# A change to a kernel

A Trainium2 kernel in raw Bass. Each change is traced through the code before it is run; then its result is given, and at the end why.

## The inputs

From the reference program:

~~~python
D_MODEL = 1024
BATCH = 1
SEQ = 512
DEPTH = 1
N_HEADS = 8
HEAD_DIM = 64
ATTN_WIDTH = N_HEADS * HEAD_DIM
KV_LATENT = 128
IDX_HEADS = 4
IDX_DIM = 32
TOPK_MAX = 256
Q_BLOCK = 128
ATTN_SCALE = HEAD_DIM ** -0.5
IDX_W_SCALE = (IDX_HEADS ** -0.5) * (IDX_DIM ** -0.5)
POOL_WINDOWS = (2, 4, 8, 16)
POOL_GROUPS = 4
POOL_GROUP_DIM = 128
POOL_WIDTH = POOL_GROUPS * POOL_GROUP_DIM
N_EXPERTS = 32
TOP_K = 4
D_FF = D_MODEL // 2
MOE_BLOCK = 512
SWIGLU_LIMIT = 7.0
SWIGLU_ALPHA = 1.702
RMS_EPS = 1e-6
COL_WIDTHS = (ATTN_WIDTH, KV_LATENT, IDX_HEADS * IDX_DIM, IDX_DIM, IDX_HEADS, POOL_WIDTH, D_MODEL, D_MODEL)
IN_WIDTH = sum(COL_WIDTHS)
SPLIT_OFFSETS = tuple(int(v) for v in np.cumsum(COL_WIDTHS)[:-1])
kernel_name = 'hybrid_dsa_pool_moe_adaln'
_drawn_inputs = setup_inputs
def setup_inputs(seed: int = 0) -> dict:
    key = jax.random.key(seed)
    ks = jax.random.split(key, 24)
    f32 = jnp.float32
    nrm = lambda k, shp, s: jax.random.normal(k, shp, f32) * s
    D = D_MODEL
    return {
        'x': nrm(ks[0], (BATCH, SEQ, D), 1.0),
        'c': nrm(ks[1], (BATCH, D), 1.0),
        'norm1_g': 1.0 + nrm(ks[2], (DEPTH, D), 0.05),
        'norm2_g': 1.0 + nrm(ks[3], (DEPTH, D), 0.05),
        'w_ada': nrm(ks[4], (DEPTH, D, 6 * D), 0.5 * D ** -0.5),
        'b_ada': nrm(ks[5], (DEPTH, 6 * D), 0.02),
        'w_in': nrm(ks[6], (DEPTH, D, IN_WIDTH), D ** -0.5),
        'kv_norm_g': 1.0 + nrm(ks[7], (DEPTH, KV_LATENT), 0.05),
        'w_uk': nrm(ks[8], (DEPTH, KV_LATENT, N_HEADS, HEAD_DIM), HEAD_DIM ** -0.5),
        'w_uv': nrm(ks[9], (DEPTH, KV_LATENT, N_HEADS, HEAD_DIM), KV_LATENT ** -0.5),
        'w_pool': nrm(ks[10], (DEPTH, POOL_GROUPS, POOL_GROUP_DIM, POOL_GROUP_DIM), POOL_GROUP_DIM ** -0.5),
        'pool_scale': 1.0 + nrm(ks[11], (DEPTH, POOL_WIDTH), 0.1),
        'w_a_up': nrm(ks[12], (DEPTH, ATTN_WIDTH, D), ATTN_WIDTH ** -0.5),
        'w_b_up': nrm(ks[13], (DEPTH, POOL_WIDTH, D), POOL_WIDTH ** -0.5),
        'w_out': nrm(ks[14], (DEPTH, D, D), D ** -0.5),
        'w_router': nrm(ks[15], (DEPTH, D, N_EXPERTS), D ** -0.5),
        'b_router': nrm(ks[16], (DEPTH, N_EXPERTS), 0.01),
        'w_gu': nrm(ks[17], (DEPTH, N_EXPERTS, D, 2 * D_FF), D ** -0.5),
        'b_gu': nrm(ks[18], (DEPTH, N_EXPERTS, 2 * D_FF), 0.02),
        'w_down': nrm(ks[19], (DEPTH, N_EXPERTS, D_FF, D), D_FF ** -0.5),
        'b_down': nrm(ks[20], (DEPTH, N_EXPERTS, D), 0.02),
        'final_g': 1.0 + nrm(ks[21], (D,), 0.05),
    }
def setup_inputs(seed=0):
    import zlib
    import numpy as np
    out = dict(_drawn_inputs(seed))
    spreads = {}
    factors = {'norm1_g': 2.991,
     'kv_norm_g': 4.879,
     'b_router': 11.006,
     'b_gu': 8.0,
     'b_down': 23.288,
     'norm2_g': 2.769}
    for name, (base, spread) in spreads.items():
        noise = np.random.default_rng([zlib.crc32(name.encode()), seed]).standard_normal(out[name].shape)
        drawn = base * np.exp(spread * noise) if base else spread * noise
        out[name] = __import__('jax').numpy.asarray(drawn.astype(out[name].dtype))
    for name, factor in factors.items():
        out[name] = (out[name] * factor).astype(out[name].dtype)
    return out
~~~

## The kernel

This version passes the check below. Parts that the changes do not touch are left out, as marked.

~~~python
# ... lines 1 to 3 stand in the diff
from concourse.alu_op_type import AluOpType as ALU
F32 = mybir.dt.float32
BF16 = mybir.dt.bfloat16
F32R = mybir.dt.float32r
U32 = mybir.dt.uint32
ACT = mybir.ActivationFunctionType
AX = mybir.AxisListType
P = 128
T, D = 512, 1024
C = T // P
KD = D // P
H, HD = 8, 64
# ... lines 16 to 22 left out
NE, TOPK, DFF = 32, 4, 512
KF = DFF // P
LIMIT, ALPHA, EPS = 7.0, 1.702, 1e-6
# ... lines 26 to 35 left out
HIDDEN = -1e30
NOWHERE = 4096.0
# ... lines 38 to 46 stand in the diff
    ctx = ExitStack()
    with ctx:
        def sb(name, shape, dt=F32):
            return ctx.enter_context(nc.sbuf_tensor(name, shape, dt))
        def sem(name):
            return ctx.enter_context(nc.semaphore(name))
        h2_dram = nc.dram_tensor("h2_rows", (T, HX), F32).ap()
# ... lines 54 to 56 left out
        mix = sb("mix", [P, 4096])
# ... lines 58 to 80 left out
        wr = sb("wr", [P, KD, NE])
# ... lines 82 to 84 left out
        nm1 = sb("nm1", [P, C])
        mask = sb("mask", [P, C, NE])
# ... lines 87 to 93 stand in the diff
        cmax = sb("cmax", [P, 1])
# ... lines 95 to 99 left out
        ps = ctx.enter_context(nc.psum_tensor("ps", [P, 8, CH], F32))
# ... lines 101 to 104 left out
        parts.enter_context(nc.sbuf_tensor("parts_gap", [P, 4096], F32))
        h_lo = parts.enter_context(nc.sbuf_tensor("h_lo", [P, KD, T], F32R))
        parts.close()
        X = sb("X", [P, C, D])
        ring3 = sb("ring3", [P, 4096])
        ring = [ring012[:, 0, :], ring012[:, 1, :], ring012[:, 2, :], ring3[:, :]]
        early = ExitStack()
        hT = early.enter_context(nc.sbuf_tensor("hT", [P, KD, T], F32))
        area_b = early.enter_context(nc.sbuf_tensor("area_b", [P, 4096], F32))
# ... lines 114 to 121 stand in the diff
        qT = area_b[:, 2048:4096].rearrange("p (g t) -> p g t", g=PG)
        dT = qT
        h2 = area_a[:, :].rearrange("p (c d) -> p c d", c=C)
# ... lines 125 to 132 left out
        A2b = attn[:, 1024:2048]
        sh2b = attn[:, 2048:3072]
# ... lines 135 to 150 left out
        ss3, rstd3, ss4, rstd4 = (col[:, 32 + 4 * i:36 + 4 * i] for i in range(4))
# ... lines 152 to 155 left out
        OHE = 4
# ... lines 157 to 160 left out
        braw = T3[0:3 * NE, 0:2, :].rearrange("p a t -> p (a t)")
        bres = uvp[0:3 * NE, :, :].rearrange("p a t -> p (a t)")
# ... lines 163 to 169 stand in the diff
        actT = attn[:, 1536:1536 + KF * slots].rearrange("p (k s) -> p k s", k=KF)
# ... lines 171 to 194 left out
        before = [None if n < FR else max(m for m in range(n) if slot_of[m] == slot_of[n])
                  for n in range(len(PIECES))]
# ... lines 197 to 239 left out
        for ch in range(C):
# ... lines 241 to 249 left out
        def bank(kind, i=0):
            return ps[:, number[kind, i] % 8, :]
        piece_in = [sem(f"piece_in{i}") for i in range(4)]
# ... lines 253 to 263 left out
        uk_in, uv_in, pool_in, wr_in, bg_in = (sem("uk_in"), sem("uv_in"), sem("pool_in"),
                                               sem("wr_in"), sem("bg_in"))
        brow_in, row_out, rows_in, g2_in = sem("brow_in"), sem("row_out"), sem("rows_in"), sem("g2_in")
        h2_out, wt_out, zero_out = sem("h2_out"), sem("wt_out"), sem("zero_out")
# ... lines 268 to 276 left out
        ss3_ok, h2_ok = sem("ss3_ok"), sem("h2_ok")
        nm_ok, ex_ok, wt_ok = sem("nm_ok"), sem("ex_ok"), sem("wt_ok")
        iug_ok, ius_ok, wc_ok = sem("iug_ok"), sem("ius_ok"), sem("wc_ok")
        pool_steps, dve_steps = sem("pool_steps"), sem("dve_steps")
        up_ok, prod_ok = sem("up_ok"), sem("prod_ok")
        mask_ok, oh_ok, oh_used, idx_ok = sem("mask_ok"), sem("oh_ok"), sem("oh_used"), sem("idx_ok")
        b3_ok = sem("b3_ok")
# ... lines 284 to 294 stand in the diff
        ov_tx, ov_xt, ov_gu, ov_gt, ov_th, ov_av = (sem("ov_" + n) for n in
                                                    ("tx", "xt", "gu", "gt", "th", "av"))
        ov_ta, ov_at, ov_dn, ov_y, ov_add = (sem("ov_" + n) for n in ("ta", "at", "dn", "y", "add"))
        ov_rk, ov_i1, ov_up, ov_wc = (sem("ov_" + n) for n in ("rk", "i1", "up", "wc"))
# ... lines 299 to 303 left out
        def rows(dram):
            return dram.rearrange("(c p) d -> p c d", p=P)
# ... lines 306 to 320 stand in the diff
        BLOCKS = [(kind, m) for kind, count in (("q", 4), ("pool", PG), ("gb", KD), ("ga", KD)) for m in range(count)]
        block_no = {kb: n for n, kb in enumerate(BLOCKS)}
# ... lines 323 to 344 left out
        def turned(b):
            return ps[:, b, :].rearrange("p (k s) -> p k s", k=4)[:, :, 0:slots]
        block = ctx.enter_context(nc.Block())
        @block.sync
        def _(sp):
# ... lines 350 to 354 left out
            def used(n):
                kind, i, _ = PIECES[n]
                if kind == "a":
                    sp.wait_ge(acc_ok, i + 1)
                elif kind in ("wb", "wa"):
                    sp.wait_ge(u_lo_ok, KD if kind == "wb" else 2 * KD)
                elif kind in ("q", "pool", "gb", "ga"):
                    sp.wait_ge(b_lo_ok, block_no[LAST_JOB[kind, i]] + 1)
                else:
                    sp.wait_ge(job_done, number[LAST_JOB[kind, i]] + 1)
            for n, (kind, i, src) in enumerate(PIECES):
                if n >= FR:
                    used(before[n])
                sp.dma_start(piece(kind, i), src).then_inc(piece_in[slot_of[n]], 16)
# ... lines 369 to 400 stand in the diff
                load_rest(i * 2, 0)
# ... lines 402 to 404 left out
            sp.wait_ge(job_done, number["rout", C - 1] + 1)
            sp.dma_start(bdn, b_down[0].rearrange("e (a n) -> e a n", a=2)).then_inc(bd_in, 16)
            sp.dma_start(fgb, spread(final_g)).then_inc(fg_in, 16)
            most = sp.value_load(cmaxi[0:1, 0:1], min_val=0, max_val=T)
            with sp.If(most > slots):
# ... lines 410 to 417 stand in the diff
            for ch in range(C):
                sp.wait_ge(res_ok, ch + 1)
                sp.dma_start(rows(out[0])[:, ch, :], res[:, ch, :]).then_inc(out_done, 16)
            sp.wait_ge(out_done, 16 * C)
        @block.gpsimd
        def _(pool):
            chain = [0]
            def link(ins):
                chain[0] += 1
                ins.then_inc(pool_chain, 1)
                pool.wait_ge(pool_chain, chain[0])
# ... lines 429 to 465 left out
            for h in range(H):
                at = HD * (h % 2)
# ... lines 468 to 480 left out
            for g, w in enumerate(WINDOWS):
# ... lines 482 to 486 left out
                while span < w:
                    dst = win[:, n % 2, :]
# ... lines 489 to 494 left out
                nc.gpsimd.tensor_tensor(dT[:, g, :], dT[:, g, :], apad[:, g, PAD:PAD + T],
                                        ALU.subtract).then_inc(d_ok, 1)
# ... lines 497 to 504 left out
            pool.wait_ge(job_done, number["V", C - 1] + 1)
# ... lines 506 to 511 stand in the diff
            link(nc.gpsimd.tensor_copy(b3[2 * NE:3 * NE, :], bres[2 * NE:3 * NE, :]))
            link(nc.gpsimd.tensor_tensor(braw[2 * NE:3 * NE, :], bres[2 * NE:3 * NE, :],
                                         b3[2 * NE:3 * NE, :], ALU.subtract))
            nc.gpsimd.tensor_copy(b3[2 * NE:3 * NE, :], braw[2 * NE:3 * NE, :]).then_inc(b3_ok, 1)
# ... lines 516 to 521 left out
            pool.wait_ge(by_vec, emptied[number["row", 11]])
# ... lines 523 to 527 left out
            pool.dma_start(sh2b, spread(ada_dram[1])).then_inc(rows_in, 16)
            pool.dma_start(A2b, spread(ada_dram[2])).then_inc(rows_in, 16)
# ... lines 530 to 532 left out
            for ch in range(C):
                pool.wait_ge(h2_ok, ch + 1)
                pool.dma_start(rows(h2_dram)[:, ch, 0:D], h2[:, ch, :]).then_inc(h2_out, 16)
# ... lines 536 to 542 stand in the diff
                                        in_offset=bass.IndirectOffsetOnAxis(ap=iug[0:slots, b:b + 1], axis=0),
                                        bounds_check=last_row, oob_is_err=False).then_inc(done, 16)
            def scatter(b, which, done):
                pool.indirect_dma_start(out=y_dram, in_=Y[0:slots, b, :], in_offset=None,
                                        out_offset=bass.IndirectOffsetOnAxis(ap=which, axis=0),
                                        bounds_check=last_row, oob_is_err=False,
                                        compute_op=ALU.add).then_inc(done, 16)
            pool.wait_ge(h2_out, 16 * C)
            pool.wait_ge(wt_out, 16)
# ... lines 552 to 602 left out
        def _(act):
            chain = [0]
            def link(ins):
                chain[0] += 1
                ins.then_inc(act_chain, 1)
                act.wait_ge(act_chain, chain[0])
# ... lines 609 to 619 left out
            for ch in range(C):
                nc.scalar.activation(xn[:, ch, :], X[:, ch, :], ACT.Copy,
                                     scale=rstd[:, ch:ch + 1]).then_inc(xn_ok, 1)
# ... lines 623 to 688 left out
            for g in range(NGR):
# ... lines 690 to 709 left out
                if g == 0:
                    for i in range(PG):
                        nc.scalar.activation(zT[:, i, :], job("z", i), ACT.Copy,
                                             scale=svT[:, 24 + i:25 + i]).then_inc(by_act, 1)
# ... lines 714 to 725 left out
            for m in range(KD):
                src = job("ga", m)
                if m >= 2:
                    act.wait_ge(by_vec, emptied[number["A", m - 2]])
# ... lines 730 to 743 stand in the diff
                buffer_free(act, ("merged", k))
                nc.scalar.activation(merged_part(k, 0), mT[:, k, :], ACT.Copy)
                nc.scalar.activation(w_out_part(k, 0), piece("wo", 0)[:, k, :], ACT.Copy).then_inc(o_hi_ok, 1)
            def h2T_copy(ch):
                for half in range(2):
                    nc.scalar.activation(h2T[:, 4 * half:4 * half + 4, ch * P:(ch + 1) * P],
                                         job("h2T", 2 * ch + half).rearrange("p (k t) -> p k t", k=4),
                                         ACT.Copy).then_inc(by_act, 1)
            def logits(ch):
                act.wait_ge(wr_in, 32)
# ... lines 754 to 768 left out
            for ch in range(C):
# ... lines 770 to 776 stand in the diff
            def rows_high(e):
# ... lines 778 to 817 stand in the diff
                    with act.Fori(0, NE) as e:
# ... lines 819 to 826 stand in the diff
            act.wait_ge(ss_ok, 1)
# ... lines 828 to 834 left out
        def _(dve):
            chain = [0]
            def link(ins):
                chain[0] += 1
                ins.then_inc(dve_chain, 1)
                dve.wait_ge(dve_chain, chain[0])
# ... lines 841 to 931 left out
            def ada_rows(j):
                r, half = (j - 4) // 2, (j - 4) % 2
                row = small[32 * r:32 * r + 1, 1536 * half:1536 * half + CH]
                v.tensor_tensor(row, job("row", j)[32 * r:32 * r + 1, :], row, ALU.add).then_inc(by_vec, 1)
# ... lines 936 to 955 left out
            def up_low(kind, m):
                dve.wait_ge(u_hi_ok, (KD if kind == "A" else 0) + m + 1)
                at = buffer_of((kind, m))
# ... lines 959 to 1010 left out
            for m in range(KD):
# ... lines 1012 to 1021 left out
                v.tensor_tensor(mT[:, m, :], mT[:, m, :], t, ALU.add).then_inc(by_vec, 1)
                if m < KD - 2:
                    up_low("A", m + 1)
            for k in range(1, KD):
# ... lines 1026 to 1043 stand in the diff
                t = relu[:, ch % 2, :]
                link(v.scalar_tensor_tensor(out=t, in0=b_, scalar=0.5, in1=g1b[:, sl], op0=ALU.mult,
                                            op1=ALU.mult))
                v.tensor_tensor(X[:, ch, sl], X[:, ch, sl], t, ALU.add).then_inc(by_vec, 1)
# ... lines 1048 to 1061 left out
            v.tensor_scalar(nm1[:, :], m8[:, :, 0], -1.0, None, ALU.mult).then_inc(nm_ok, 1)
# ... lines 1063 to 1069 left out
            def token_softmax():
                dve.wait_ge(ex_ok, C)
                link(v.tensor_tensor(wts[:, :, :], ex[:, :, :], mask[:, :, :], ALU.mult))
                link(v.reduce_sum(sm[:, 0, :], wts[:, :, :], axis=AX.X))
# ... lines 1074 to 1081 stand in the diff
                                        scalar=1.0, in1=mask[:, :, :], op0=ALU.add, op1=ALU.mult))
            v.tensor_copy(cmaxi[:, :], cmax[:, :])
            v.tensor_scalar(rankm[:, :, :], rankm[:, :, :], -1.0, None, ALU.add).then_inc(by_vec, 1)
            dve.wait_ge(by_vec, emptied[number["rank", 0]])
            def rows_low(e):
                dve.wait_ge(xh_ok, e + 1)
                for half in range(2):
# ... lines 1089 to 1097 stand in the diff
                link(v.tensor_scalar(ixa[:, 1, lo:lo + n], b_[:, :, 0], float(P), None, ALU.mult))
                link(v.tensor_tensor(ixa[:, 1, lo:lo + n], b_[:, :, 1], ixa[:, 1, lo:lo + n], ALU.add))
                return v.tensor_tensor(idx[:, lo:lo + n], ixa[:, 0, lo:lo + n], ixa[:, 1, lo:lo + n], ALU.add)
            for g in range(NE // OHE):
# ... lines 1102 to 1110 left out
                if g == 1:
# ... lines 1112 to 1124 stand in the diff
                dve.wait_ge(dn_done, e + 1)
                dve.wait_ge(wc_ok, e + 1)
                if reused:
                    dve.wait_ge(y_added, e * 16 - 16)
                for half in range(2):
                    sl = slice(half * CH, (half + 1) * CH)
                    last = v.scalar_tensor_tensor(out=Y[0:slots, b, sl], in0=ps[0:slots, 2 + half, :],
# ... lines 1132 to 1170 stand in the diff
                with dve.Fori(0, OVER) as r:
                    v.tensor_scalar(rankm[:, :, :], rankm[:, :, :], -float(slots), None, ALU.add).then_inc(ov_rk, 1)
                    dve.wait_ge(ov_rk, r + 1)
                    dve.sem_inc(dve_steps, 1)
                    with dve.Fori(0, NE) as e:
# ... lines 1176 to 1184 left out
                        v.tensor_scalar(ixa[:, 1, 0:1], b_[:, 0:1], float(P), None, ALU.mult).then_inc(ov_i1, 1)
                        dve.wait_ge(ov_i1, n * 2 + 1)
# ... lines 1187 to 1203 stand in the diff
                            sl = slice(half * CH, (half + 1) * CH)
                            last = v.scalar_tensor_tensor(out=Y[0:slots, 0, sl], in0=ps[0:slots, 2 + half, :],
# ... lines 1206 to 1230 left out
        def _(pe):
            mm = nc.tensor.matmul
# ... lines 1233 to 1252 left out
            for i in range(8):
# ... lines 1254 to 1256 left out
                for k in range(4):
                    at = (4 * half + k) * P
# ... lines 1259 to 1361 left out
            def branch(kind, m):
# ... lines 1363 to 1365 left out
                at = buffer_of((kind, m))
# ... lines 1367 to 1378 left out
            def h2_turn(ch):
                pe.wait_ge(h2_ok, ch + 1)
                for half in range(2):
                    b_ = start("h2T", 2 * ch + half)
                    for k in range(4):
                        at = (4 * half + k) * P
# ... lines 1385 to 1427 left out
            def turn_rows(b, done):
# ... lines 1429 to 1431 left out
                last.then_inc(done, 1)
            def biases(e, half):
# ... lines 1434 to 1453 stand in the diff
                for e in range(g * OHE, (g + 1) * OHE):
                    b_ = bank("ix", min(g, 1))
                    at = 3 * (e if g == 0 else e - OHE)
# ... lines 1457 to 1465 left out
            pe.wait_ge(xg_in[0], 16)
# ... lines 1467 to 1476 stand in the diff
                for k in range(KF):
                    last = nc.tensor.transpose(ps[:, 6, k * P:k * P + slots], av[:, k * P:(k + 1) * P],
                                               ident[0:slots, 0:slots])
                last.then_inc(done, 1)
            def down(w, done):
                for half in range(2):
                    for k in range(KF):
# ... lines 1484 to 1504 stand in the diff
            expert(1, 1, 0)
# ... lines 1506 to 1509 left out
            pe.wait_ge(wt_ok, 1)
            for ch in range(C):
# ... lines 1512 to 1521 stand in the diff
                    with pe.Fori(0, NE) as e:
# ... lines 1523 to 1527 left out
                        pe.wait_ge(ov_xg, n * 16 + 16)
# ... lines 1529 to 1536 stand in the diff
                        down(down_w[0], ov_dn)
# ... lines 1538 to 1564 left out
~~~

## The check

Each version is built for the chip and then run in the instruction-level simulator with its race detector on. The run must end, and the outputs must be finite and agree with the reference within bounds. A version can fail by a data race, a semaphore race, a deadlock, NaN or inf, wrong values, a read of memory that it has not written, or a refusal by the build. The simulator fills memory that was never written with NaN and refuses most reads of bytes that still belong to an earlier tile.

## Change 1, to the kernel above

~~~diff
--- before.py
+++ after.py
@@ -1,3 +1,4 @@
+import math
 from contextlib import ExitStack
 import concourse.bass as bass
 from concourse import mybir
@@ -38,9 +39,11 @@
 SLOTS = 96
 HX = D + NE
 CH = 512
-GK = 2
-GP = KD // GK
+HK = KD // 2
+KFR = 2
 NG = 4
+SEQ = KD + KFR
+SIG_MAX = 1.0 / (1.0 + math.exp(-ALPHA * LIMIT))
 def trunk(nc, x, c, norm1_g, norm2_g, w_ada, b_ada, w_in, kv_norm_g, w_uk, w_uv, w_pool, pool_scale,
           w_a_up, w_b_up, w_out, w_router, b_router, w_gu, b_gu, w_down, b_down, final_g, out,
           slots=SLOTS):
@@ -87,7 +90,6 @@
         maskh = sb("maskh", [P, C, NE], BF16)
         sm = sb("sm", [P, 2, C])
         wts = sb("wts", [P, C, NE])
-        wth = sb("wth", [P, C, NE])
         rankm = sb("rankm", [P, C, NE])
         ixa = sb("ixa", [P, 2, NE])
         idx = sb("idx", [P, NE], U32)
@@ -114,8 +116,9 @@
         area_a = early.enter_context(nc.sbuf_tensor("area_a", [P, 4096], F32))
         early.close()
         late = sb("late", [P, 4, T])
-        xhl = sb("xhl", [P, 2, KD, P], F32R)[:, :, :, 0:slots]
-        whl = sb("whl", [P, NG, 2, GK, CH], F32R)
+        xhl = sb("xhl", [P, 2, KD, slots], F32R)
+        ahl = sb("ahl", [P, 2, KFR, slots], F32R)
+        whl = sb("whl", [P, NG, 2, D], F32R)
         q_latT = hT
         xn = area_a[:, :].rearrange("p (c d) -> p c d", c=C)
         zT = area_b[:, 0:2048].rearrange("p (g t) -> p g t", g=PG)
@@ -163,7 +166,6 @@
         XG = apad[:, :, :].rearrange("p g t -> p (g t)").rearrange("p (b d) -> p b d", b=2)
         xgT = mix[:, 0:KD * slots].rearrange("p (k s) -> p k s", k=KD)
         Y = mix[:, 1024:3072].rearrange("p (b d) -> p b d", b=2)
-        gt = mix[0:slots, 3072:3584]
         up1 = mix[0:slots, 3584:4096]
         th = attn[0:slots, 512:1024]
         av = attn[0:slots, 1024:1536]
@@ -284,11 +286,12 @@
         act_chain, dve_chain, pool_chain = sem("act_chain"), sem("dve_chain"), sem("pool_chain")
         xg_in = [sem("xg_in0"), sem("xg_in1")]
         tx_done = sem("tx_done")
-        gt_ok, th_ok, av_ok = sem("gt_ok"), sem("th_ok"), sem("av_ok")
+        th_ok, av_ok = sem("th_ok"), sem("av_ok")
         hi_ok, lo_ok = sem("hi_ok"), sem("lo_ok")
         granule_used = sem("granule_used")
         xh_ok, xl_ok = sem("xh_ok"), sem("xl_ok")
         ta_done, actT_ok, dn_done, y_ok = sem("ta_done"), sem("actT_ok"), sem("dn_done"), sem("y_ok")
+        ah_ok, al_ok = sem("ah_ok"), sem("al_ok")
         y_added = sem("y_added")
         ov_go, ov_w, ov_oh, ov_ix, ov_idx, ov_xg = (sem("ov_" + n) for n in
                                                     ("go", "w", "oh", "ix", "idx", "xg"))
@@ -306,15 +309,25 @@
         def spread(row, n=D):
             return row.rearrange("(o n) -> o n", o=1).broadcast_to([P, n])
         def expert_pieces(e):
-            gu = w_gu[0, bass.ds(e, 1), :, :].rearrange("a (k p) n -> p (a k) n", p=P)
-            dn = w_down[0, bass.ds(e, 1), :, :].rearrange("a (k p) n -> p (a k) n", p=P)
-            return gu[:, :, 0:DFF], gu[:, :, DFF:2 * DFF], dn
+            gu = w_gu[0, bass.ds(e, 1), :, :].rearrange("a (p k) n -> p (a k n)", k=KD)
+            dn = w_down[0, bass.ds(e, 1), :, :].rearrange("a (p k) n -> p (a k n)", k=KF)
+            return gu[:, 0:HK * D], gu[:, HK * D:KD * D], dn
         SG, SU, SD = FR - 1, slot_of[NFP - 3], (slot_of[NFP - 2], slot_of[NFP - 1])
-        gate_w, up_w = (ring[s].rearrange("p (k n) -> p k n", k=KD) for s in (SG, SU))
+        gu_w = [ring[s].rearrange("p (k n) -> p k n", k=HK) for s in (SG, SU)]
         down_w = [ring[s].rearrange("p (k n) -> p k n", k=KF) for s in SD]
         front_of = [slot_of.count(s) for s in range(FR)]
         def came(eng, slot, n):
             eng.wait_ge(piece_in[slot], n * 16 + 16 * (front_of[slot] + 1))
+        def up_at(e, i):
+            return i if isinstance(e, int) and e == 0 else e * SEQ - KFR + i
+        def down_at(e, i):
+            return e * SEQ + SEQ - KFR + KD + i
+        def buffer_at(parity, i, down=False):
+            return ((2 + parity) * SEQ + (SEQ - KFR + KD if down else -KFR) + i) % NG
+        def up_buffer(e, parity, i):
+            return i % NG if isinstance(e, int) and e == 0 else buffer_at(parity, i)
+        def gu_part(i):
+            return gu_w[i // HK][:, i % HK, :]
         def front_came(eng, kind, i=0):
             n = place[kind, i]
             eng.wait_ge(piece_in[slot_of[n]], 16 * (slot_of[:n + 1].count(slot_of[n])))
@@ -369,32 +382,32 @@
                 if n == 3:
                     sp.dma_start(kvgb[:, :], spread(kv_norm_g[0], LAT)).then_inc(kvg_in, 16)
                 if n == 5:
-                    sp.dma_start(wr[:, :, :], w_router[0].rearrange("(k p) n -> p k n", p=P)).then_inc(wr_in, 16)
+                    sp.dma_start(wr[:, :, :], w_router[0].rearrange("(p k) n -> p k n", k=KD)).then_inc(wr_in, 16)
                     sp.dma_start(br[:, :], b_router[0].rearrange("(e o) -> e o", o=1)).then_inc(wr_in, 16)
             sp.wait_ge(job_done, number["ga", KD - 1] + 1)
             for ch in range(C):
                 sp.dma_start(X[:, ch, :], rows(x[0])[:, ch, :]).then_inc(x_back[ch], 16)
             srcs = expert_pieces(0)
-            for j, slot, dst in ((1, SU, up_w), (0, SG, gate_w), (2, SD[0], down_w[0])):
+            for j, slot, dst in ((1, SU, ring[SU]), (0, SG, ring[SG]), (2, SD[0], ring[SD[0]])):
                 if j:
                     used(NFP - 4 + j)
                 else:
                     sp.wait_ge(job_done, number["out", 2 * C - 2] + 1)
                 sp.dma_start(dst, srcs[j]).then_inc(piece_in[slot], 16)
             def load_gate(e):
-                sp.wait_ge(lo_ok, e * 2 * GP - GP)
-                sp.dma_start(gate_w, expert_pieces(e)[0]).then_inc(piece_in[SG], 16)
+                sp.wait_ge(lo_ok, up_at(e - 1, HK))
+                sp.dma_start(ring[SG], expert_pieces(e)[0]).then_inc(piece_in[SG], 16)
             def load_rest(e, b, first=False, last=False):
                 if first:
                     used(NFP - 1)
-                    sp.dma_start(down_w[b], expert_pieces(e)[2]).then_inc(piece_in[SD[b]], 16)
-                sp.wait_ge(lo_ok, e * 2 * GP)
-                sp.dma_start(up_w, expert_pieces(e)[1]).then_inc(piece_in[SU], 16)
+                    sp.dma_start(ring[SD[b]], expert_pieces(e)[2]).then_inc(piece_in[SD[b]], 16)
+                sp.wait_ge(lo_ok, up_at(e - 1, KD))
+                sp.dma_start(ring[SU], expert_pieces(e)[1]).then_inc(piece_in[SU], 16)
                 if not last:
                     load_gate(e + 1)
                 if not first:
                     sp.wait_ge(dn_done, e - 1)
-                    sp.dma_start(down_w[b], expert_pieces(e)[2]).then_inc(piece_in[SD[b]], 16)
+                    sp.dma_start(ring[SD[b]], expert_pieces(e)[2]).then_inc(piece_in[SD[b]], 16)
             load_gate(1)
             load_rest(1, 1, first=True)
             with sp.Fori(1, NE // 2 - 1) as i:
@@ -410,8 +423,8 @@
                 with sp.Fori(0, OVER) as r:
                     with sp.Fori(0, NE) as e:
                         sp.wait_ge(ov_go, r * NE + e + 1)
-                        for d_, s_ in zip((gate_w, up_w, down_w[0]), expert_pieces(e)):
-                            sp.dma_start(d_, s_).then_inc(ov_w, 16)
+                        for slot, s_ in zip((SG, SU, SD[0]), expert_pieces(e)):
+                            sp.dma_start(ring[slot], s_).then_inc(ov_w, 16)
             sp.wait_ge(moe_done, 1)
             for ch in range(C):
                 sp.dma_start(Yin[:, ch, :], rows(y_dram)[:, ch, :]).then_inc(y_in[ch], 16)
@@ -506,6 +519,7 @@
             for part in range(3):
                 pool.dma_start(braw[part * NE:(part + 1) * NE, :], b_gu[0]).then_inc(bg_in, 16)
             pool.wait_ge(bg_in, 48)
+            link(nc.gpsimd.tensor_scalar(braw[:, DFF:2 * DFF], braw[:, DFF:2 * DFF], 1.0, 0.0, ALU.add, ALU.add))
             link(nc.gpsimd.tensor_copy(b3, braw))
             link(nc.gpsimd.tensor_tensor(bres, braw, b3, ALU.subtract))
             nc.gpsimd.tensor_copy(b3[NE:2 * NE, :], bres[NE:2 * NE, :])
@@ -536,7 +550,7 @@
             pool.wait_ge(ss3_ok, C)
             pool.dma_start(g2b, spread(ada_dram[3])).then_inc(g2_in, 16)
             pool.wait_ge(wt_ok, 1)
-            pool.dma_start(rows(h2_dram)[:, :, D:HX], wth[:, :, :]).then_inc(wt_out, 16)
+            pool.dma_start(rows(h2_dram)[:, :, D:HX], wts[:, :, :]).then_inc(wt_out, 16)
             last_row = pool.to_reg(T - 1)
             def gather(b, done):
                 pool.indirect_dma_start(out=XG[0:slots, b, :], out_offset=None, in_=h2_dram,
@@ -730,14 +744,19 @@
                 nc.scalar.activation(relu[:, m % 2, :], src, ACT.Tanh, scale=0.5).then_inc(by_act, 1)
                 up_high("A", m)
                 block_high(block_no["ga", m] + 2)
-            def weights_high(e, up, first=False):
-                came(act, SU if up else SG, e)
-                w = up_w if up else gate_w
-                for j in range(GP):
-                    if not first:
-                        act.wait_ge(granule_used, e * 2 * GP + (up * GP + j - NG + 1))
-                    nc.scalar.activation(whl[:, j % NG, 0, :, :], w[:, j * GK:(j + 1) * GK, :],
-                                         ACT.Copy).then_inc(hi_ok, 1)
+            def hi_part(n, buf, part):
+                if not isinstance(n, int) or n >= NG:
+                    act.wait_ge(granule_used, n - NG + 1)
+                nc.scalar.activation(whl[:, buf, 0, :], part, ACT.Copy).then_inc(hi_ok, 1)
+            def up_high_parts(e, parity, lo, hi):
+                for i in range(lo, hi):
+                    if i % HK == 0:
+                        came(act, SU if i else SG, e)
+                    hi_part(up_at(e, i), up_buffer(e, parity, i), gu_part(i))
+            def down_high_parts(e, parity, half_e):
+                came(act, SD[parity], half_e)
+                for i in range(KFR):
+                    hi_part(down_at(e, i), buffer_at(parity, i, down=True), down_w[parity][:, i, :])
             for k in range(KD):
                 front_came(act, "wo", 0)
                 act.wait_ge(by_vec, emptied[number["A", k]])
@@ -770,7 +789,7 @@
                 nc.scalar.activation(ex[:, ch, :], lg[:, ch, 0:NE], ACT.Exp, bias=nm1[:, ch:ch + 1]).then_inc(ex_ok, 1)
             act.wait_ge(h2_out, 16 * C)
             act.wait_ge(zero_out, 16 * 8)
-            weights_high(0, 0, first=True)
+            up_high_parts(0, 0, 0, HK)
             def xgT_copy(ok):
                 nc.scalar.activation(xgT[:, 0:4, :], turned(4), ACT.Copy)
                 nc.scalar.activation(xgT[:, 4:8, :], turned(5), ACT.Copy).then_inc(ok, 1)
@@ -778,40 +797,46 @@
                 act.wait_ge(tx_done, e + 1)
                 nc.scalar.activation(xhl[:, 0, 0:4, :], turned(4), ACT.Copy)
                 nc.scalar.activation(xhl[:, 0, 4:8, :], turned(5), ACT.Copy).then_inc(xh_ok, 1)
-            def tanh_gate(e):
-                act.wait_ge(gt_ok, e + 1)
-                nc.scalar.activation(th, gt, ACT.Tanh, scale=0.5 * ALPHA).then_inc(th_ok, 1)
+            def gate_sigmoid(e):
+                act.wait_ge(granule_used, up_at(e, KD))
+                nc.scalar.activation(th, ps[0:slots, 0, :], ACT.Sigmoid, scale=ALPHA).then_inc(th_ok, 1)
             def token_weights(e, b):
                 nc.scalar.activation(WC[0:slots, b:b + 1], XG[0:slots, b, bass.ds(e + D, 1)], ACT.Copy).then_inc(wc_ok, 1)
             def actT_copy(e):
                 act.wait_ge(ta_done, e + 1)
-                nc.scalar.activation(actT[:, :, :], turned(6), ACT.Copy).then_inc(actT_ok, 1)
-            def expert(e, b, last=False):
-                weights_high(e, 1)
-                tanh_gate(e)
+                nc.scalar.activation(ahl[:, 0, :, :], turned(6)[:, 0:KFR, :], ACT.Copy).then_inc(ah_ok, 1)
+                nc.scalar.activation(actT[:, KFR:KF, :], turned(6)[:, KFR:KF, :], ACT.Copy).then_inc(actT_ok, 1)
+            def expert(e, b, half_e, last=False):
+                up_high_parts(e, b, HK, KD)
+                down_high_parts(e - 1, 1 - b, half_e + b - 1)
                 if not last:
-                    weights_high(e + 1, 0)
+                    up_high_parts(e + 1, 1 - b, 0, 2)
+                gate_sigmoid(e)
+                if not last:
                     rows_high(e + 1)
+                    up_high_parts(e + 1, 1 - b, 2, HK)
                 actT_copy(e)
                 if not last:
                     act.wait_ge(y_ok, e)
                     token_weights(e + 1, 1 - b)
             rows_high(0)
             token_weights(0, 0)
-            weights_high(0, 1)
-            tanh_gate(0)
-            weights_high(1, 0)
+            up_high_parts(0, 0, HK, KD)
+            up_high_parts(1, 1, 0, 2)
+            gate_sigmoid(0)
             rows_high(1)
             token_weights(1, 1)
+            up_high_parts(1, 1, 2, HK)
             actT_copy(0)
-            expert(1, 1)
-            expert(2, 0)
+            expert(1, 1, 0)
+            expert(2, 0, 1)
             with act.Fori(1, NE // 2 - 1) as i:
-                expert(i * 2 + 1, 1)
-                expert(i * 2 + 2, 0)
+                expert(i * 2 + 1, 1, i)
+                expert(i * 2 + 2, 0, i + 1)
             act.wait_ge(wtT_done, 1)
             nc.scalar.activation(wtT, ps[0:NE, 7, :], ACT.Copy).then_inc(wtT_ok, 1)
-            expert(NE - 1, 1, last=True)
+            expert(NE - 1, 1, NE // 2 - 1, last=True)
+            down_high_parts(NE - 1, 1, NE // 2 - 1)
             most = act.value_load(cmaxi[0:1, 0:1], min_val=0, max_val=T)
             with act.If(most > slots):
                 with act.Fori(0, OVER) as r:
@@ -819,8 +844,8 @@
                         n = r * NE + e
                         act.wait_ge(ov_tx, n + 1)
                         xgT_copy(ov_xt)
-                        act.wait_ge(ov_gt, n + 1)
-                        nc.scalar.activation(th, gt, ACT.Tanh, scale=0.5 * ALPHA).then_inc(ov_th, 1)
+                        act.wait_ge(ov_gu, n * 2 + 1)
+                        nc.scalar.activation(th, ps[0:slots, 0, :], ACT.Sigmoid, scale=ALPHA).then_inc(ov_th, 1)
                         act.wait_ge(ov_ta, n + 1)
                         nc.scalar.activation(actT[:, :, :], turned(6), ACT.Copy).then_inc(ov_at, 1)
                         nc.scalar.activation(WC[0:slots, 0:1], XG[0:slots, 0, bass.ds(e + D, 1)], ACT.Copy).then_inc(ov_wc, 1)
@@ -1026,18 +1051,24 @@
                 merged_low(k)
             dve.wait_ge(rows_in, 64)
             link(v.scalar_tensor_tensor(out=A2b, in0=A2b, scalar=1.0, in1=n2b, op0=ALU.add, op1=ALU.mult))
-            def weights_low(e, up, granules=range(GP)):
-                w = up_w if up else gate_w
-                for j in granules:
-                    dve.wait_ge(hi_ok, e * 2 * GP + (up * GP + j + 1))
-                    v.tensor_tensor(whl[:, j % NG, 1, :, :], w[:, j * GK:(j + 1) * GK, :], whl[:, j % NG, 0, :, :],
-                                    ALU.subtract).then_inc(lo_ok, 1)
+            def lo_part(n, buf, part):
+                dve.wait_ge(hi_ok, n + 1)
+                v.tensor_tensor(whl[:, buf, 1, :], part, whl[:, buf, 0, :], ALU.subtract).then_inc(lo_ok, 1)
+            def up_low_parts(e, parity, lo, hi):
+                for i in range(lo, hi):
+                    lo_part(up_at(e, i), up_buffer(e, parity, i), gu_part(i))
+            def down_low_parts(e, parity):
+                for i in range(KFR):
+                    lo_part(down_at(e, i), buffer_at(parity, i, down=True), down_w[parity][:, i, :])
+            def by_k(row):
+                return row.rearrange("p (q k) -> p k q", k=KD)
             def h2_rows(ch):
                 dve.wait_ge(ss3_ok, ch + 1)
                 link(v.reciprocal(rstd3[:, ch:ch + 1], ss3[:, ch:ch + 1]))
-                link(v.scalar_tensor_tensor(out=h2[:, ch, :], in0=X[:, ch, :], scalar=rstd3[:, ch:ch + 1],
-                                            in1=A2b, op0=ALU.mult, op1=ALU.mult))
-                v.tensor_tensor(h2[:, ch, :], h2[:, ch, :], sh2b, ALU.add).then_inc(h2_ok, 1)
+                rows_ = h2[:, ch, :].rearrange("p (k q) -> p k q", k=KD)
+                link(v.scalar_tensor_tensor(out=rows_, in0=by_k(X[:, ch, :]), scalar=rstd3[:, ch:ch + 1],
+                                            in1=by_k(A2b), op0=ALU.mult, op1=ALU.mult))
+                v.tensor_tensor(rows_, rows_, by_k(sh2b), ALU.add).then_inc(h2_ok, 1)
             def x1_half(ch, half):
                 b_ = job("out", 2 * ch + half)
                 sl = slice(half * CH, (half + 1) * CH)
@@ -1074,8 +1105,7 @@
                 link(v.reciprocal(sm[:, 1, :], sm[:, 0, :]))
                 for ch in range(C):
                     last = v.tensor_scalar(wts[:, ch, :], wts[:, ch, :], sm[:, 1, ch:ch + 1], None, ALU.mult)
-                link(last)
-                v.tensor_scalar(wth[:, :, :], wts[:, :, :], 0.5, None, ALU.mult).then_inc(wt_ok, 1)
+                last.then_inc(wt_ok, 1)
             b_ = job("rank")
             v.tensor_reduce(cmax[:, :], b_[:, C * NE:(C + 1) * NE], op=ALU.max, axis=AX.X)
             link(v.scalar_tensor_tensor(out=rankm[:, :, :], in0=b_[:, 0:C * NE].rearrange("p (c e) -> p c e", c=C),
@@ -1089,9 +1119,21 @@
                     ks = slice(4 * half, 4 * half + 4)
                     last = v.tensor_tensor(xhl[:, 1, ks, :], turned(4 + half), xhl[:, 0, ks, :], ALU.subtract)
                 last.then_inc(xl_ok, 1)
-            def gate_limit(e):
-                dve.wait_ge(granule_used, e * 2 * GP + GP)
-                v.tensor_scalar(gt, ps[0:slots, 0, :], LIMIT, None, ALU.min).then_inc(gt_ok, 1)
+            def act_low(e):
+                dve.wait_ge(ah_ok, e + 1)
+                v.tensor_tensor(ahl[:, 1, :, :], turned(6)[:, 0:KFR, :], ahl[:, 0, :, :], ALU.subtract).then_inc(al_ok, 1)
+            def by_f(row):
+                return row.rearrange("s (q k) -> s k q", k=KF)
+            def activate(up_done, th_done, gate, prod, done, n):
+                dve.wait_ge(*up_done)
+                v.tensor_scalar(up1, ps[0:slots, 1, :], LIMIT + 1.0, 1.0 - LIMIT, ALU.min, ALU.max).then_inc(gate, 1)
+                dve.wait_ge(gate, n)
+                dve.wait_ge(*th_done)
+                v.scalar_tensor_tensor(out=up1, in0=th, scalar=SIG_MAX, in1=up1, op0=ALU.min,
+                                       op1=ALU.mult).then_inc(prod, 1)
+                dve.wait_ge(prod, n)
+                v.scalar_tensor_tensor(out=av.rearrange("s (k q) -> s k q", k=KF), in0=by_f(ps[0:slots, 0, :]),
+                                       scalar=LIMIT, in1=by_f(up1), op0=ALU.min, op1=ALU.mult).then_inc(done, 1)
             def token_rows(b_, lo, n):
                 b_ = b_[:, 0:3 * n].rearrange("p (e a) -> p e a", a=3)
                 v.tensor_scalar(ixa[:, 0, lo:lo + n], b_[:, :, 2], -NOWHERE, NOWHERE, ALU.mult, ALU.add)
@@ -1112,13 +1154,11 @@
                     dve.wait_ge(oh_used, 1)
                     token_rows(bank("ix", 0), 0, OHE).then_inc(idx_ok, 1)
                 if g == 2:
-                    weights_low(0, 0)
+                    up_low_parts(0, 0, 0, HK)
                 if g == 3:
                     rows_low(0)
                 if g == 5:
-                    weights_low(0, 1)
-                    gate_limit(0)
-            weights_low(1, 0, range(1))
+                    up_low_parts(0, 0, HK, KD)
             dve.wait_ge(oh_used, NE // OHE)
             token_rows(bank("ix", 1), OHE, NE - OHE).then_inc(idx_ok, 1)
             def weighted(e, b, reused=True):
@@ -1132,39 +1172,32 @@
                                                   scalar=WC[0:slots, b:b + 1], in1=g2b[0:slots, sl],
                                                   op0=ALU.mult, op1=ALU.mult)
                 last.then_inc(y_ok, 1)
-            def expert(e, first=False, last=False):
-                if not first:
-                    weights_low(e, 1)
-                    gate_limit(e)
-                    if not last:
-                        weights_low(e + 1, 0)
-                dve.wait_ge(granule_used, e * 2 * GP + 2 * GP)
-                v.tensor_scalar(up1, ps[0:slots, 1, :], LIMIT, -LIMIT, ALU.min, ALU.max).then_inc(up_ok, 1)
-                dve.wait_ge(up_ok, e + 1)
-                v.scalar_tensor_tensor(out=up1, in0=up1, scalar=1.0, in1=gt, op0=ALU.add,
-                                       op1=ALU.mult).then_inc(prod_ok, 1)
-                if not last and not first:
+            def gated(e):
+                activate((granule_used, up_at(e, KD)), (th_ok, e + 1), up_ok, prod_ok, av_ok, e + 1)
+            def expert(e, b, reused=True, last=False):
+                up_low_parts(e, b, HK, KD)
+                down_low_parts(e - 1, 1 - b)
+                if not last:
+                    up_low_parts(e + 1, 1 - b, 0, 2)
+                gated(e)
+                if not last:
                     rows_low(e + 1)
-                dve.wait_ge(prod_ok, e + 1)
-                dve.wait_ge(th_ok, e + 1)
-                v.scalar_tensor_tensor(out=av, in0=th, scalar=1.0, in1=up1, op0=ALU.add,
-                                       op1=ALU.mult).then_inc(av_ok, 1)
-                if first:
-                    rows_low(e + 1)
-                    weights_low(e + 1, 0, range(1, GP))
+                    up_low_parts(e + 1, 1 - b, 2, HK)
+                weighted(e - 1, 1 - b, reused)
+                act_low(e)
             dve.wait_ge(g2_in, 16)
-            expert(0, first=True)
-            expert(1)
-            weighted(0, 0, reused=False)
-            expert(2)
-            weighted(1, 1, reused=False)
+            up_low_parts(1, 1, 0, 2)
+            gated(0)
+            rows_low(1)
+            up_low_parts(1, 1, 2, HK)
+            act_low(0)
+            expert(1, 1, reused=False)
+            expert(2, 0, reused=False)
             with dve.Fori(1, NE // 2 - 1) as i:
-                expert(i * 2 + 1)
-                weighted(i * 2, 0)
-                expert(i * 2 + 2)
-                weighted(i * 2 + 1, 1)
-            expert(NE - 1, last=True)
-            weighted(NE - 2, 0)
+                expert(i * 2 + 1, 1)
+                expert(i * 2 + 2, 0)
+            expert(NE - 1, 1, last=True)
+            down_low_parts(NE - 1, 1)
             weighted(NE - 1, 1)
             most = dve.value_load(cmaxi[0:1, 0:1], min_val=0, max_val=T)
             with dve.If(most > slots):
@@ -1187,17 +1220,7 @@
                         v.tensor_tensor(ixa[:, 1, 0:1], b_[:, 1:2], ixa[:, 1, 0:1], ALU.add).then_inc(ov_i1, 1)
                         dve.wait_ge(ov_i1, n * 2 + 2)
                         v.tensor_tensor(iug[:, 0:1], ixa[:, 0, 0:1], ixa[:, 1, 0:1], ALU.add).then_inc(ov_idx, 1)
-                        dve.wait_ge(ov_gu, n * 2 + 1)
-                        v.tensor_scalar(gt, ps[0:slots, 0, :], LIMIT, None, ALU.min).then_inc(ov_gt, 1)
-                        dve.wait_ge(ov_gu, n * 2 + 2)
-                        v.tensor_scalar(up1, ps[0:slots, 1, :], LIMIT, -LIMIT, ALU.min, ALU.max).then_inc(ov_up, 1)
-                        dve.wait_ge(ov_up, n * 2 + 1)
-                        v.scalar_tensor_tensor(out=up1, in0=up1, scalar=1.0, in1=gt, op0=ALU.add,
-                                               op1=ALU.mult).then_inc(ov_up, 1)
-                        dve.wait_ge(ov_up, n * 2 + 2)
-                        dve.wait_ge(ov_th, n + 1)
-                        v.scalar_tensor_tensor(out=av, in0=th, scalar=1.0, in1=up1, op0=ALU.add,
-                                               op1=ALU.mult).then_inc(ov_av, 1)
+                        activate((ov_gu, n * 2 + 2), (ov_th, n + 1), ov_up, ov_gt, ov_av, n + 1)
                         dve.wait_ge(ov_wc, n + 1)
                         dve.wait_ge(ov_dn, n + 1)
                         for half in range(2):
@@ -1434,20 +1457,24 @@
                 pe.wait_ge(b3_ok, 1)
                 mm(ps[0:slots, half, :], sel3[:, bass.ds(e, 1)].broadcast_to([3 * NE, slots]), b3[:, half * CH:(half + 1) * CH],
                    start=True, stop=False)
-            def up_half(e, half, w, done):
-                biases(e, half)
-                for k in range(KD):
-                    last = mm(ps[0:slots, half, :], xgT[:, k, :], w[:, k, :], start=False, stop=(k == KD - 1))
-                last.then_inc(done, 1)
-            def up_half_parts(e, half):
-                biases(e, half)
-                for j in range(GP):
-                    pe.wait_ge(lo_ok, e * 2 * GP + (half * GP + j + 1))
-                    for q in range(GK):
-                        k = j * GK + q
-                        for a, b in ((0, 0), (0, 1), (1, 0)):
-                            last = mm(ps[0:slots, half, :], xhl[:, a, k, :], whl[:, j % NG, b, q, :], start=False,
-                                      stop=(k == KD - 1 and a == 1))
+            def up_whole(e, done):
+                for half in range(2):
+                    biases(e, half)
+                    for k in range(KD):
+                        last = mm(ps[0:slots, half, :], xgT[:, k, :], gu_part(k)[:, half * CH:(half + 1) * CH], start=False,
+                                  stop=(k == KD - 1))
+                    last.then_inc(done, 1)
+            def up_parts(e, parity, lo, hi):
+                if lo == 0:
+                    for half in range(2):
+                        biases(e, half)
+                for k in range(lo, hi):
+                    pe.wait_ge(lo_ok, up_at(e, k) + 1)
+                    at = up_buffer(e, parity, k)
+                    for a, b in ((0, 0), (0, 1), (1, 0)):
+                        for half in range(2):
+                            last = mm(ps[0:slots, half, :], xhl[:, a, k, :], whl[:, at, b, half * CH:(half + 1) * CH],
+                                      start=False, stop=(k == KD - 1 and a == 1))
                     last.then_inc(granule_used, 1)
             def places(g):
                 pe.wait_ge(oh_ok, g + 1)
@@ -1467,10 +1494,10 @@
             turn_rows(0, tx_done)
             places(3)
             pe.wait_ge(xl_ok, 1)
-            up_half_parts(0, 0)
+            up_parts(0, 0, 0, HK)
             places(4)
             places(5)
-            up_half_parts(0, 1)
+            up_parts(0, 0, HK, KD)
             places(6)
             places(7)
             def turn_act(done):
@@ -1484,21 +1511,34 @@
                         last = mm(ps[0:slots, 2 + half, :], actT[:, k, :], w[:, k, half * CH:(half + 1) * CH],
                                   start=(k == 0), stop=(k == KF - 1))
                 last.then_inc(done, 1)
+            def down_parts(e, parity, half_e):
+                pe.wait_ge(actT_ok, e + 1)
+                pe.wait_ge(al_ok, e + 1)
+                for i in range(KFR):
+                    pe.wait_ge(lo_ok, down_at(e, i) + 1)
+                    at = buffer_at(parity, i, down=True)
+                    for a, b in ((0, 0), (0, 1), (1, 0)):
+                        for half in range(2):
+                            last = mm(ps[0:slots, 2 + half, :], ahl[:, a, i, :], whl[:, at, b, half * CH:(half + 1) * CH],
+                                      start=(i == 0 and a + b == 0), stop=False)
+                    last.then_inc(granule_used, 1)
+                came(pe, SD[parity], half_e)
+                for k in range(KFR, KF):
+                    for half in range(2):
+                        last = mm(ps[0:slots, 2 + half, :], actT[:, k, :], down_w[parity][:, k, half * CH:(half + 1) * CH],
+                                  start=False, stop=(k == KF - 1))
+                last.then_inc(dn_done, 1)
             def expert(e, b, half_e, first=False, last=False):
                 if not first:
                     pe.wait_ge(xl_ok, e + 1)
-                    for half in range(2):
-                        up_half_parts(e, half)
+                    up_parts(e, b, 0, KD)
                 if not last:
                     pe.wait_ge(xg_in[1 - b], (half_e + b) * 16 + 16)
                     turn_rows(1 - b, tx_done)
                 if not first:
-                    pb = 1 - b
-                    came(pe, SD[pb], half_e + b - 1)
-                    pe.wait_ge(actT_ok, e)
                     if not isinstance(e, int) or e > 1:
                         pe.wait_ge(y_ok, e - 1)
-                    down(down_w[pb], dn_done)
+                    down_parts(e - 1, 1 - b, half_e + b - 1)
                 pe.wait_ge(av_ok, e + 1)
                 turn_act(ta_done)
             expert(0, 0, 0, first=True)
@@ -1512,10 +1552,8 @@
                 last = nc.tensor.transpose(ps[0:NE, 7, ch * P:(ch + 1) * P], wts[:, ch, :], ident[:, :])
             last.then_inc(wtT_done, 1)
             expert(NE - 1, 1, NE // 2 - 1, last=True)
-            pe.wait_ge(actT_ok, NE)
             pe.wait_ge(y_ok, NE - 1)
-            came(pe, SD[1], NE // 2 - 1)
-            down(down_w[1], dn_done)
+            down_parts(NE - 1, 1, NE // 2 - 1)
             most = pe.value_load(cmaxi[0:1, 0:1], min_val=0, max_val=T)
             with pe.If(most > slots):
                 with pe.Fori(0, OVER) as r:
@@ -1529,8 +1567,7 @@
                         turn_rows(0, ov_tx)
                         pe.wait_ge(ov_xt, n + 1)
                         pe.wait_ge(ov_w, n * 48 + 48)
-                        for half, w in enumerate((gate_w, up_w)):
-                            up_half(e, half, w, ov_gu)
+                        up_whole(e, ov_gu)
                         pe.wait_ge(ov_av, n + 1)
                         turn_act(ov_ta)
                         pe.wait_ge(ov_at, n + 1)
~~~

### Trace

**Step 1. The diff in order.**
- Constants: GK/GP go; HK=4, KFR=2, SEQ=10 and SIG_MAX come.
- SBUF: `wth` and `gt` removed; `xhl` is cut to `slots`; `ahl` is new; `whl` becomes [P,4,2,1024].
- Semaphores: `gt_ok` out; `ah_ok`, `al_ok` in.
- `expert_pieces`: rows are split `(p k)`; new index helpers `up_at`, `down_at`, `buffer_at`.
- sync: router layout, `lo_ok` thresholds, whole-ring destinations.
- gpsimd: +1 on the up bias; `wts` is stored in place of `wth`.
- ACT: granule copies, sigmoid from bank 0, a split copy of bank 6.
- DVE: lo parts, permuted h2 rows, `activate`, `act_low`.
- PE: `up_parts` on banks 0/1, `down_parts` on banks 2/3, `up_whole`.

**Step 2. Space.** `wth` frees 512 B. `xhl` goes from 8192 to 6144 B, `ahl` adds 1536 B, and `whl` stays at 32768 B. The net is 1024 B less per partition, so growth is no concern.

**Step 3. Is the layout permuted consistently?** The weight row is d = p*8+k. h2 block k holds X at q*8+k, so after the transpose partition q holds d = q*8+k. The router uses the same split. For the down projection f = p*4+k, and `by_f` puts act[q*4+k] at av[k][q]. All agree. The merge `(a k n)` joins a size-1 dimension whose step (1048576) is not k's extent (8192). Whether the builder drops it is not shown, and no finding rests on it.

**Step 4. Is the arithmetic equal?** The up bias carries +1, and the clamp `LIMIT + 1.0, 1.0 - LIMIT` is the old clamp shifted. Sigmoid is monotone, so min(sig, SIG_MAX) equals the sigmoid of the clipped gate. The old (1+tanh) needed a factor 0.5, which `wth` supplied; both are gone together. Values agree.

**Step 5. Banks 0 and 1.** `biases` for half 1 now runs before `places(4)`. Could an old reader of bank 1 remain? PE waits `xl_ok` 1 first, behind the earlier DVE reads, and `rows_high(0)` is behind the ACT reads. Later experts pass `pe.wait_ge(av_ok, e + 1)`, which follows the DVE reads and, through `th_ok`, the ACT read of bank 0. Closed.

**Step 6. Granule numbers, first trips.** `up_at(0,i)` = 0..7 and `up_at(1,i)` = 8..15. `down_at(0,i)` = 0+10-2+8+i = 16, 17. `up_at(2,i)` = 18..25 and `down_at(1,i)` = 26, 27. ACT order is 0..7, 8, 9, 10, 11, 12..15, 16, 17, 18, 19, and so on. DVE makes the lo parts and PE consumes in the same order. Buffers: n=18 gives 2, and `buffer_at(0,0)` = (20-2)%4 = 2. n=26 gives 2, and `buffer_at(1,0,down=True)` = (30+16)%4 = 2. They match.

**Step 7. Waits on the first trips.** `hi_part` waits `granule_used` ≥ n-3. n=4 waits for 1. n=12 waits for 9, which `up_parts(1)` gives once `rows_low(1)` has raised `xl_ok` to 2; that DVE call depends on nothing later. n=18 and n=19 wait for 15 and 16, both from `up_parts(1)`. n=20 and n=21 wait for 17 and 18, from `down_parts(0)`, whose lo parts 16 and 17 precede `gated(1)` on DVE. No cycle here.

**Step 8. Middle trip, i=7.** `expert(15,1,7)`: up 148..155, down(14) 156, 157, up(16) 158..165. `load_gate(16)` waits `lo_ok` ≥ `up_at(15,4)` = 152, which is four parts into expert 15. The down(14) load is index 7: `half_e + b - 1` = 7. `load_rest` refills that slot only after `dn_done`, so no later load can meet ACT's wait. Consistent.

**Step 9. Bank 6.** `actT_copy` raises `ah_ok` on its first copy, then ACT reads `turned(6)[:, KFR:KF, :]`. DVE's `act_low` waits only `ah_ok` and reads `turned(6)[:, 0:KFR, :]`, the same bank and quadrants. Does anything order them? No line does. The Trainium skill (PSUM, Partial Sum Buffer) says that ScalarE and VectorE on one bank and quadrant collide even when both read. There is no byte conflict, as both only read. Whether this simulator's detector counts two reads is not shown. It is a possible fault, kept open.

**Step 10. Reuse of ahl, av, th.** `turn_act(e)` follows `down_parts(e-1)`, which waits `actT_ok` and `al_ok` ≥ e, so bank 6 and `ahl` are free. `activate` waits `granule_used` from `up_parts(e)`, behind `turn_act(e-1)`, so `av` is free.

**Step 11. Last trip.** Expert 31: up is 310-2+i = 308..315. Its `down_high_parts(30)` is 300+16+i = 316, 317. With `last=True` no up(32) follows. Then comes `down_high_parts(NE - 1, 1, NE // 2 - 1)`: `down_at(31,0)` = 31*10+10-2+8 = 326. The next granule actually made is number 318. The formula assumes the eight parts 318..325 of an expert 32, which do not exist.

Does a line bring the count up? `granule_used` rises once per up part and once per down part: 32*8 + 31*2 = 318 before the last down. `hi_part(326, ...)` executes `act.wait_ge(granule_used, n - NG + 1)`, which is ≥ 323. PE can add to the count only in `down_parts(31)`, where `pe.wait_ge(lo_ok, down_at(e, i) + 1)` needs 327 while `lo_ok` stands at 318. DVE's `lo_part` waits `hi_ok` ≥ 327, also standing at 318. Even two more increments would reach only 320. ACT, DVE and PE all stop.

**Step 12. Overflow branch.** `activate` uses `ov_up` and `ov_gt` once per n, each with n+1; `ov_gu` gives 2n+1 and 2n+2. Consistent, though it lies after the hang.

**Step 13. Weighing.** The hang at the last expert's down projection is met on every schedule: 323 is demanded of a count that stops at 318. The bank 6 read pair would come earlier but depends on how the detector treats two reads. The forecast is a deadlock, with the bank conflict as the lesser alternative.

Verdict before the run: it deadlocks (chance of passing: 3 in 100).

### Result

The version failed with a data race.

~~~text
PsumBankConflict: PSUM bank conflict (core 0): DVE READ(ps) and the earlier Activation READ(ps) both use PSUM bank 6, partitions 0-31, and nothing orders them: the earlier instruction is Activation instruction #272 and engine DVE is only synchronized with Activation instructions through #271.
Prior Instruction I-1222 : ACT Activation out=[dt.float32@attn_set+1728:[[5184, 128], [1, 192]]] in=[dt.float32@ps_set+3328:[[4096, 128], [128, 2], [1, 96]], 0, 1, 0] func=ActivationFunctionType.Copy  update:S[actT_ok]++1
Current Instruction I-2671 : DVE TensorTensor wait:S[ah_ok]>=1 out=[dt.float32r@ahl_set+192:[[384, 128], [1, 192]]] in=[dt.float32@ps_set+3072:[[4096, 128], [128, 2], [1, 96]], dt.float32r@ahl_set:[[384, 128], [1, 192]]] op=AluOpType.subtract  update:S[al_ok]++1
~~~

## Trying a fix

Step 9: ACT #272, raising `actT_ok`, reads bank 6 while `act_low` (I-2671) knows ACT only through #271, which raised `ah_ok`. `act_low` must also wait `actT_ok`; `down_parts` already protects the next write. Step 11's wrong number is also mended: 326 becomes 318 in `down_at`.

~~~diff
--- before.py
+++ after.py
@@ -322,5 +322,6 @@
             return i if isinstance(e, int) and e == 0 else e * SEQ - KFR + i
         def down_at(e, i):
-            return e * SEQ + SEQ - KFR + KD + i
+            following = 0 if isinstance(e, int) and e == NE - 1 else KD
+            return e * SEQ + SEQ - KFR + following + i
         def buffer_at(parity, i, down=False):
             return ((2 + parity) * SEQ + (SEQ - KFR + KD if down else -KFR) + i) % NG
@@ -1122,4 +1123,5 @@
             def act_low(e):
                 dve.wait_ge(ah_ok, e + 1)
+                dve.wait_ge(actT_ok, e + 1)
                 v.tensor_tensor(ahl[:, 1, :, :], turned(6)[:, 0:KFR, :], ahl[:, 0, :, :], ALU.subtract).then_inc(al_ok, 1)
             def by_f(row):
~~~

ACT issues both bank 6 copies with no wait between them, so waiting for `actT_ok` orders both reads and adds no cycle. The last down parts become 318 and 319, asking `granule_used` for 315 and 316 of an available 318. Dropping eight keeps buffers 2 and 3, so `buffer_at` stays right. The remaining risk is in the left-out Pool code and the merged `(a k n)` pattern, which the first failure could have hidden. Chance of passing: 84 in 100.

The patched version passed the check.

The run confirms that the patched version passes; it was not run on a chip. The `actT_ok` wait cures the bank 6 fault with real order. It gives up only the overlap of `act_low` with ACT's second copy, which was the fault itself, and makes the `ah_ok` wait redundant. The `down_at` hunk was not tested alone, so the run does not prove that it was needed. The printed code shows no other such place; the left-out lines could not be read for one.

## Why change 1 failed

The deciding rule comes from the Trainium skill (PSUM, Partial Sum Buffer): two engines may not use one bank × quadrant unordered, reads against reads included, even at disjoint columns. Before the change `actT_copy` was a single ScalarE read, and the expert code had no DVE read of `turned(6)`, so no pair existed.

A second rule is broken too, though not in what this run reported: a wait may ask only for a count that the program can reach. Before the change granule numbers followed one formula, `e * 2 * GP`, with no part of a next expert counted in between.

A chip would be exposed to the bank conflict too. By that page, overlapping ScalarE and VectorE reads of one bank × quadrant raise `PSUM_COLLISION` and mostly return wrong data. The second ACT read follows directly on the increment that frees DVE, so overlap is likely (not run).

The trace in hindsight. Step 9 found the exact pair and wrote that "No line does" order it, but kept it open because "Whether this simulator's detector counts two reads is not shown." The check runs with a race detector, and the page cited in the step counts two reads as a collision. That was enough to rank the pair as the likely failure.

Step 13 then ranked the faults wrongly. It called the hang the forecast and the pair a lesser alternative. The missing order is in the program on every schedule and is met at expert 0; the hang needs expert 31.

Step 11's arithmetic holds, but the run stopped before that deadlock, so it was never seen. The patched version does not have it: `down_at` now gives 318 and 319 for the last expert.

To carry over. When a change gives a second engine a read of a PSUM bank, check that each access of the first engine to that bank × quadrant is ordered before or after the new read, even where both only read disjoint columns. Here the increment that DVE waited on came one ACT read too early. Rank an unordered pair met at the first trip above a hang at the last.
